# A change to a kernel

A Trainium2 kernel in raw Bass. Each change is traced through the code before it is run; then its result is given, and at the end why.

## The inputs

From the reference program:

~~~python
D_MODEL = 1024
BATCH = 1
SEQ = 256
DEPTH = 2
CHUNK = 64
Q_BLOCK = 128
HEAD_DIM = 64
ATTN_HEADS = D_MODEL // 128
CONV_GROUPS = D_MODEL // 256
HGRN_HEADS = D_MODEL // 256
CONV_WIDTH = 3
ATTN_W = ATTN_HEADS * HEAD_DIM
CONV_C = CONV_GROUPS * HEAD_DIM
HGRN_W = HGRN_HEADS * HEAD_DIM
D_MIX = ATTN_W + CONV_C + HGRN_W
IN_SIZES = (ATTN_W, ATTN_W, ATTN_W, ATTN_HEADS,
            CONV_C, CONV_C, CONV_C,
            HGRN_W, HGRN_W, HGRN_W, HGRN_W)
D_IN = sum(IN_SIZES)
IN_SPLITS = [int(v) for v in np.cumsum(IN_SIZES)[:-1]]
D_FF = (7 * D_MODEL) // 2
N_EXPERTS = 8
TOP_K = 2
N_DENSE = (DEPTH + 1) // 2
N_MOE = DEPTH // 2
EPS = 1e-6
FORGET_BIAS_MEAN = 3.0
MASK_VALUE = -1e30
MASK_LOG_DECAY = -1e4
TINY = 1e-30
GRID_W = 64
A_HEADS = 8
A_KV_HEADS = 2
A_GROUP = A_HEADS // A_KV_HEADS
A_HEAD_DIM = 64
AXIAL_THETA = 10000.0
B_HEADS = 8
B_QK_DIM = 32
B_V_DIM = 2 * B_QK_DIM
B_ROT_DIM = B_QK_DIM // 4
ROPE_THETA = 500000.0
C_HEADS = 8
C_Q_RANK = 384
def setup_inputs(seed=0):
    out = dict(first_inputs(seed))
    for name, value in second_inputs(seed + 1).items():
        if name != "x":
            out[name + "_2"] = value
    return out
def setup_inputs(seed=0):
    import zlib
    import numpy as np
    out = dict(_drawn_inputs(seed))
    spreads = {}
    factors = {'hgrn_lb_logits': 6.948,
     'moe_router_b': 4.407,
     'ln1_g_2': 6.103,
     'a_q_norm_2': 8.0,
     'a_k_norm_2': 8.0,
     'b_lambda_2': 5.302,
     'b_subln_2': 8.0,
     'c_q_norm_2': 8.0,
     'c_kv_norm_2': 8.0,
     'ln2_g_2': 3.248,
     'final_g_2': 2.739}
    for name, (base, spread) in spreads.items():
        noise = np.random.default_rng([zlib.crc32(name.encode()), seed]).standard_normal(out[name].shape)
        drawn = base * np.exp(spread * noise) if base else spread * noise
        out[name] = __import__('jax').numpy.asarray(drawn.astype(out[name].dtype))
    for name, factor in factors.items():
        out[name] = (out[name] * factor).astype(out[name].dtype)
    return out
~~~

## The kernel

This version passes the check below. Parts that the changes do not touch are left out, as marked.

~~~python
import itertools
from contextlib import ExitStack
import numpy as np
import concourse.bass as bass
from concourse import mybir
F32 = mybir.dt.float32
F32R = mybir.dt.float32r
ACT = mybir.ActivationFunctionType
ALU = mybir.AluOpType
AX = mybir.AxisListType.X
P = 128
S = 256
NT = S // P
D = 1024
DK = D // P
DEPTH = 2
HD = 64
NH = 8
SLOT = [0, 2, 1, 3]
# ... lines 20 to 28 left out
LEVELS = 8
# ... lines 30 to 37 left out
QW = NOPE + ROT
# ... lines 39 to 60 left out
TABLES1 = ("tri", "cmask", "bsum", "lmask", "onehot", "lbw")
TABLES2 = ("cosA", "sinA", "rotA", "cosB", "sinB", "rotB", "cosC", "sinC", "rotC", "selC", "selCT")
# ... lines 63 to 68 left out
class Counts:
    def __init__(self):
        self.of = {}
    def next(self, sem, k=1):
        return self.of.setdefault(sem.name, Count()).next(k)
    def now(self, sem):
        return self.of.setdefault(sem.name, Count()).n
class Heads:
    def __init__(self, pair, value, place, dst, keys=S, bias=None, decay=None, less=None):
        self.pair, self.value, self.place, self.dst = pair, value, place, dst
        self.keys, self.bias, self.decay, self.less = keys, bias, decay, less
class Projection:
    def __init__(self, dst, tokens=False, scale=1.0, func=ACT.Copy, then=None, layer=None, wide=None):
        self.dst, self.tokens, self.scale, self.func = dst, tokens, scale, func
        self.then, self.layer, self.wide = then, layer, wide
def build(nc, io):
    ctx = ExitStack()
    with ctx:
        def sem(name):
            return ctx.enter_context(nc.semaphore(name))
        x_loaded, small_loaded, tables_loaded, stored = (
# ... lines 90 to 102 stand in the diff
                             "hn_applied"))
        scored, biased, max_ready, exped, probs_ready, turned, pt_ready, mixed, mixed_out = (
            sem(n) for n in ("scored", "biased", "max_ready", "exped", "probs_ready", "turned", "pt_ready",
# ... lines 106 to 139 left out
        top = (nc.sbuf_base + 63) // 64 * 64
        def at(name, shape, offset, dtype=F32):
            return nc.alloc_sbuf_tensor_at(name, shape, dtype, offset=offset)
# ... lines 143 to 147 left out
        class Region:
            def __init__(self, start):
                self.top = start
            def put(self, name, shape, dtype=F32):
                t = at(name, shape, self.top, dtype)
                self.top += rows(shape)
                return t
        base = Region(top)
# ... lines 156 to 158 left out
        xT = base.put("xT", [P, DK, S])
        slow_raw = at("slow_raw", [P, UNIT], base.top)
        hT = base.put("hT", [P, DK, S])
        at_hhi = base.top
        hhi = base.put("hhi", [P, DK, S], F32R)
        at_hlo = base.top
        hlo = base.put("hlo", [P, DK, S], F32R)
# ... lines 166 to 176 stand in the diff
        selw = base.put("selw", [P, DK, 16])
        stat = base.put("stat", [P, PB, 8])
        overflow = base.put("overflow", [1, 1], mybir.dt.int32)
        arena = base.top
        PS = ctx.enter_context(nc.psum_tensor("PS", [P, 8, 512], F32))
        def banks(b, n):
            return PS[:, b:b + n, :].rearrange("p b c -> p (b c)")
        def pair(t, i):
            return t[:, 2 * i:2 * i + 2, :].rearrange("p t s -> p (t s)")
        def flat(t):
            return t[:].rearrange("p t s -> p (t s)")
        c1 = Region(arena)
        tri = c1.put("tri", [P, NT, S])
        iota = c1.put("iota", [P, P])
        at_moe = c1.top
# ... lines 192 to 198 stand in the diff
        rgs = c1.put("rgs", [P, 2, S])
        rw = Region(c1.top)
        cx = rw.put("cx", [P, 2, S])
# ... lines 202 to 207 left out
        rd = Region(rw.top)
        rk = rd.put("rk", [P, 2, S])
        rkt = rd.put("rkt", [P, NT, S])
# ... lines 211 to 222 stand in the diff
        rh = Region(rd.top)
        qe = [rh.put(f"qe{t}", [P, 2, LEVELS, P]) for t in range(NT)]
        ke = [rh.put(f"ke{t}", [P, 2, LEVELS, P]) for t in range(NT)]
        aT = rh.put("aT", [P, NT, 512])
        aX = hT[:, 2:4, :].rearrange("p t s -> p (t s)")
        am = hT[:, 0:2, :].rearrange("p t s -> p (t s)")
        ry = Region(rw.top)
# ... lines 230 to 249 left out
        r = Region(at_places)
        ohi = r.put("ohi", [P, D], F32R)
        olo = r.put("olo", [P, D], F32R)
        rows_hi_T = at("rows_hi_T", [P, NT, D], at_hhi, F32R)
        rows_lo_T = at("rows_lo_T", [P, NT, D], at_hlo, F32R)
        slots = small[:, 384:400]
# ... lines 256 to 266 stand in the diff
        r = Region(soft)
        chi = r.put("chi", [P, 5, S], F32R)
        clo = r.put("clo", [P, 5, S], F32R)
        r = Region(soft)
        y2hi = r.put("y2hi", [P, 12, S], F32R)
        y2lo = r.put("y2lo", [P, 12, S], F32R)
        r = Region(rp.top)
# ... lines 274 to 310 left out
        def fox_heads(l):
            jobs = []
            for t in range(NT):
                for c in range(2):
                    def head(i, c=c):
                        return 4 * c + SLOT[i]
                    def operands(i, t=t, head=head):
                        h = head(i)
                        lo = HD * (h % 2)
                        return (qkT[lo:lo + HD, h // 2, t * P:(t + 1) * P],
# ... lines 321 to 327 stand in the diff
                        dst=yT[:, 2 * c:2 * c + 2, t * P:(t + 1) * P]))
            return jobs
        def axial_heads():
            jobs = []
            for t in range(NT):
                for c in range(2):
                    def operands(i, t=t, c=c):
                        h, lo = 4 * (i // 2) + 2 * c + i % 2, HD * (i // 2)
                        return qa[lo:lo + HD, h % 4, t * P:(t + 1) * P], qa[lo:lo + HD, 4, :]
                    jobs.append(Heads(operands,
                                      value=lambda i, b: va[:, b, i // 2 * HD:(i // 2 + 1) * HD],
                                      place=lambda i: (HD * (i % 2), i // 2),
                                      dst=y2[:, c:4:2, t * P:(t + 1) * P]))
            return jobs
        def four_heads(t, c, operands, value, y_tiles, less=None):
            return Heads(lambda i: operands(4 * c + SLOT[i], t),
                         value=value and (lambda i, b: value(4 * c + SLOT[i], b)),
                         place=lambda i: (HD * (SLOT[i] % 2), SLOT[i] // 2),
                         dst=y2[:, y_tiles + 2 * c:y_tiles + 2 * c + 2, t * P:(t + 1) * P], less=less)
        def diff_heads():
            jobs = []
            for t in range(NT):
                for c in range(2):
                    for part in range(2):
                        def operands(h, t, part=part):
                            lo = HD * (h % 2) + 32 * part
# ... lines 354 to 371 left out
        def sync_program(sp):
            def load(s):
                if s >= RAW:
                    sp.wait_ge(lo_ready, s - RAW + 1)
                if U_FIRST <= s < U_SECOND:
                    src = io["wm"][MOE_ORDER[s - U_FIRST]]
                else:
                    src = io["ws"][s if s < U_FIRST else s - U_MOE]
                sp.dma_start(raw[s % RAW][:], src).then_inc(raw_landed[s % RAW], 16)
            sp.dma_start(xT[:], io["xT"]).then_inc(x_loaded, 16)
# ... lines 382 to 390 stand in the diff
            sp.wait_ge(expert_added, 4 * NE)
            flag = sp.value_load(overflow[0:1, 0:1], min_val=0, max_val=1)
            with sp.If(flag > 0):
                for r in range(1, ROUNDS):
                    with sp.Fori(0, NE) as e:
                        for i in range(PER_G * GE):
                            n = (r - 1) * U_MOE + i
                            sp.wait_ge(over_used, e * (PER_G * GE) + (n + 1))
                            sp.dma_start(slow_raw[:], io["wm"][bass.ds(e * (PER_G * GE) + i, 1), :, :].rearrange(
                                "a p n -> p (a n)")).then_inc(over_landed, 16)
                sp.wait_ge(over_added, 4 * NE * (ROUNDS - 1))
            for name in TABLES2:
                sp.dma_start(tables[name][:], io[name]).then_inc(tables_loaded, 16)
            for s in range(U_SECOND + RAW, U_ALL):
                load(s)
            for j in range(DK // 2):
                sp.wait_ge(h_scaled, 4 * 8 + j + 1)
                sp.dma_start(io["out"][:, 2 * j:2 * j + 2, :], hT[:, 2 * j:2 * j + 2, :]).then_inc(stored, 16)
            sp.wait_ge(stored, 16 * (DK // 2))
        def scalar_program(act):
# ... lines 411 to 413 left out
            def after(sem, k=1):
                act.wait_ge(sem, C.next(sem, k))
            def step(ins):
                ins.then_inc(act_chain, 1)
                act.wait_ge(act_chain, C.next(act_chain))
            def split_hi(s):
# ... lines 420 to 422 left out
                act.activation(whi[s % SPLIT][:], raw[s % RAW][:], ACT.Copy).then_inc(hi_ready, 1)
# ... lines 424 to 428 left out
            def norm(i, split=True):
                for j in range(DK // 2):
# ... lines 431 to 434 left out
                    act.activation(hT[:, 2 * j:2 * j + 2, :], xT[:, 2 * j:2 * j + 2, :], ACT.Square).then_inc(squared, 1)
                after(summed)
                act.activation(rstd, PS[:, SUMS, 0:S], ACT.Sqrt, bias=epsc[:], scale=1.0 / D).then_inc(rooted, 1)
                for j in range(DK // 2):
                    C.next(h_scaled)
                    if split:
                        act.wait_ge(h_scaled, C.now(h_scaled))
                        act.activation(hhi[:, 2 * j:2 * j + 2, :], hT[:, 2 * j:2 * j + 2, :], ACT.Copy).then_inc(h_hi, 1)
            def out_of(bank, dst, scale=1.0, func=ACT.Copy, wide=None):
                act.wait_ge(unit_used, take())
                src = PS[:, bank, :] if wide is None else PS[:, bank, :].rearrange("p (t c) -> p t c", t=wide)
                act.activation(dst, src, func, scale=scale).then_inc(drained, 1)
# ... lines 447 to 453 left out
            def head_norm(src, nt, rows_, scale, sq):
                act.activation(sq, src, ACT.Square).then_inc(hn_squared, 1)
                fill()
                after(hn_summed)
                act.activation(rs[0:rows_, :], PS[0:rows_, SUMS, 0:S], ACT.Sqrt, bias=epsc[0:rows_, :],
                               scale=scale).then_inc(hn_rooted, 1)
                fill()
            def attention(jobs, pbs, pts, fill_every=1):
# ... lines 462 to 464 left out
                for n in range(len(jobs) + 2):
                    if n < len(jobs):
                        j, pb, b, w = jobs[n], pbs[n % PB], 2 * (n % 2), jobs[n].keys
                        sp = PS[:, b:b + 2, :].rearrange("p b (h k) -> p b h k", h=2)
                        m, z = stat[:, n % PB, 0:4], stat[:, n % PB, 4:8]
                        if n >= PB:
                            act.wait_ge(turned, turned_before + turns[n - PB + (jobs[n - PB].value is None)])
# ... lines 472 to 477 left out
                    if n >= 2 and jobs[n - 2].value:
                        after(mixed)
                        act.activation(jobs[n - 2].dst, PS[:, 6, 0:2 * P].rearrange("p (t q) -> p t q", t=2),
                                       ACT.Copy).then_inc(mixed_out, 1)
# ... lines 482 to 484 left out
                    if 1 <= n <= len(jobs) and jobs[n - 1].value:
# ... lines 486 to 490 left out
                        act.activation(pts[k % 2][:, :, 0:kb, :], tp[:, :, 0:kb, :], ACT.Copy).then_inc(pt_ready, 1)
                        k += 1
            def decays():
                act.wait_ge(drained, C.now(drained))
                act.activation(flat(lf), flat(zf), ACT.Sigmoid).then_inc(z_sigmoid, 1)
                act.activation(flat(rkt), flat(zf), ACT.Sigmoid, scale=-1.0).then_inc(z_sigmoid, 1)
# ... lines 497 to 499 left out
            def first_mixer(l):
# ... lines 501 to 505 left out
                if l == 0:
                    after(lb_shifted)
                    act.activation(lbw[:], lbw[:], ACT.Exp).then_inc(lb_exped, 1)
                z, a, e = (ft[:, i, :].rearrange("p (t h) -> p t h", t=NT) for i in range(3))
                after(flogit_taken)
                step(act.activation(a, z, ACT.Abs))
                step(act.activation(e, a, ACT.Exp, scale=-1.0))
                act.activation(a, e, ACT.Ln, bias=1.0).then_inc(softplus_done, 1)
# ... lines 514 to 520 stand in the diff
                attention(fox_heads(l), pb1, pt1)
                fill(len(fillers))
                after(rk_turned)
                act.activation(flat(rk), PS[:, 6, :], ACT.Copy).then_inc(rk_ready, 1)
# ... lines 525 to 528 left out
                act.activation(aX.rearrange("p (b s) -> p b s", b=2), PS[:, 0:2, 0:2 * P], ACT.Copy).then_inc(cross_taken, 1)
                after(hgrn_done)
                act.activation(pair(yT, 3), PS[:, 5, :], ACT.Copy).then_inc(hgrn_taken, 1)
                after(hgrn_taken)
                act.wait_ge(mixed_out, C.now(mixed_out))
                after(conv_ready)
                head_norm(yT[:], DK, 16, 1.0 / HD, hT[:])
                for j in range(DK // 2):
# ... lines 537 to 539 left out
                    act.activation(yhi[:, 2 * j:2 * j + 2, :], yT[:, 2 * j:2 * j + 2, :], ACT.Copy).then_inc(y_hi, 1)
                for j in range(DK // 2):
                    take()
            def swiglu():
                def up(g):
# ... lines 545 to 549 left out
                    act.activation(ahi[i][:], sil[i][:].rearrange("p (t s) -> p t s", t=2), ACT.Copy).then_inc(ff_hi, 1)
# ... lines 551 to 555 left out
            def routed(r):
                for i in range(16):
                    es, k, b = slice(4 * (i // DK), 4 * (i // DK) + 4), i % DK, i % 4 * 2
                    after(gathered)
                    act.activation(xghi[:, es, k, :], PS[:, b, :].rearrange("p (e s) -> p e s", e=4),
                                   ACT.Copy).then_inc(taken_act, 1)
                after(places_turned)
                act.activation(pm[:].rearrange("p e s -> p (e s)"), banks(0, 4), ACT.Copy).then_inc(places_taken, 1)
# ... lines 564 to 606 left out
            def second_mixer(l):
# ... lines 608 to 641 left out
                for i in range(2):
                    act.wait_ge(unit_used, take())
                    act.activation(qc[0:QW, 4 * i:4 * i + 4, :],
                                   banks(4 + 2 * i, 2).rearrange("p (h s) -> p h s", s=S)[0:QW, :, :], ACT.Copy,
                                   scale=QW ** -0.5).then_inc(drained, 1)
# ... lines 647 to 710 left out
        def vector_program(dve):
# ... lines 712 to 714 left out
            def after(sem, k=1):
                dve.wait_ge(sem, C.next(sem, k))
            def step(ins):
                ins.then_inc(dve_chain, 1)
                dve.wait_ge(dve_chain, C.next(dve_chain))
            def split_lo(s):
                dve.wait_ge(hi_ready, s + 1)
                dve.tensor_tensor(wlo[s % SPLIT][:], raw[s % RAW][:], whi[s % SPLIT][:].bitcast(F32),
                                  ALU.subtract).then_inc(lo_ready, 1)
# ... lines 724 to 728 left out
            def norm(i, split=True):
# ... lines 730 to 732 left out
                for j in range(DK // 2 + 1):
# ... lines 734 to 738 left out
                    if j and split:
                        ts = slice(2 * j - 2, 2 * j)
                        after(h_hi)
                        dve.tensor_tensor(hlo[:, ts, :], hT[:, ts, :], hhi[:, ts, :].bitcast(F32),
                                          ALU.subtract).then_inc(h_ready, 1)
# ... lines 744 to 752 left out
                    if f.then == "conv":
                        short_conv(f.layer)
# ... lines 755 to 761 stand in the diff
                    after(hn_spread)
                    for t in range(t0, min(t0 + 2, nt)):
                        ins = dve.scalar_tensor_tensor(
                            out=dst[:, t, :], in0=dst[:, t, :], scalar=gain(t),
                            in1=PS[:, b, (t - t0) * S:(t - t0 + 1) * S], op0=ALU.mult, op1=ALU.mult)
                    ins.then_inc(hn_applied, 1)
                    C.next(hn_applied)
            def rope(buf, nt, n, which, tmp):
# ... lines 770 to 775 left out
                dve.tensor_tensor(tmp, out[0:n, 0:nt, :], wide(sin), ALU.mult).then_inc(rope_taken, 1)
# ... lines 777 to 780 left out
            def attention(jobs, pbs, fill_every=1):
# ... lines 782 to 784 left out
                for n in range(len(jobs) + 2):
                    if n < len(jobs):
                        j, pb, b, w = jobs[n], pbs[n % PB], 2 * (n % 2), jobs[n].keys
                        sp = PS[:, b:b + 2, :].rearrange("p b (h k) -> p b h k", h=2)
                        m, z = stat[:, n % PB, 0:4], stat[:, n % PB, 4:8]
                        after(scored)
                        if j.bias:
                            if n >= PB:
                                dve.wait_ge(turned, turned_before + turns[n - PB])
                            for i in range(4):
                                col, mask = j.bias(i)
# ... lines 796 to 805 left out
                    if n < len(jobs):
# ... lines 807 to 817 left out
                        if j.value is None:
                            dve.wait_ge(probs_ready, C.now(probs_ready))
            def lower_bounds():
# ... lines 821 to 824 left out
                dve.tensor_tensor(b, b, m, ALU.subtract).then_inc(lb_shifted, 1)
# ... lines 826 to 834 left out
            def short_conv(l):
                w = vec1(l, "conv").rearrange("p (t j) -> p t j", t=2)
                dve.wait_ge(drained, C.now(drained))
# ... lines 838 to 844 left out
                dve.tensor_tensor(pair(yT, 2), flat(cb), flat(cy), ALU.mult).then_inc(conv_ready, 1)
# ... lines 846 to 857 left out
            def first_mixer(l):
# ... lines 859 to 865 left out
                fb = vec1(l, "fbias").unsqueeze(1).to_broadcast([P, NT, NH])
                after(flogit_done)
                dve.tensor_tensor(z, PS[:, 6, 0:NT * NH].rearrange("p (t h) -> p t h", t=NT), fb,
                                  ALU.add).then_inc(flogit_taken, 1)
# ... lines 870 to 877 stand in the diff
                for t in range(NT):
                    if t == 0:
                        decayed(0)
                    for v in range(LEVELS):
                        b = v % 4 * 2
                        after(level_done)
                        mask = lmask[:, v, :].unsqueeze(1).unsqueeze(1).to_broadcast([P, 2, 2, P])
                        dst = aT[:, t, :] if v == 0 else am
                        dve.tensor_tensor(dst.rearrange("p (b g s) -> p b g s", b=2, g=2),
                                          PS[:, b:b + 2, 0:2 * P].rearrange("p b (g s) -> p b g s", g=2), mask,
                                          ALU.mult).then_inc(level_masked, 1)
# ... lines 889 to 896 left out
                dve.wait_ge(hn_applied, C.now(hn_applied))
                dve.tensor_tensor(pair(yT, 3), pair(yT, 3), flat(rgs), ALU.mult).then_inc(y_gated, 1)
                for j in range(DK // 2):
                    ts = slice(2 * j, 2 * j + 2)
                    after(y_hi)
                    dve.tensor_tensor(ylo[:, ts, :], yT[:, ts, :], yhi[:, ts, :].bitcast(F32),
                                      ALU.subtract).then_inc(y_split, 1)
# ... lines 904 to 918 left out
            def swiglu():
                def up(g):
# ... lines 921 to 925 left out
                    dve.tensor_tensor(sil[i][:], sil[i][:], PS[:, 5 + 2 * i, :], ALU.mult).then_inc(act_mult, 1)
                    after(ff_hi)
                    dve.tensor_tensor(alo[i][:], sil[i][:].rearrange("p (t s) -> p t s", t=2),
                                      ahi[i][:].bitcast(F32), ALU.subtract).then_inc(ff_ready, 1)
# ... lines 930 to 1060 left out
            def second_mixer(l):
# ... lines 1062 to 1086 left out
                dve.tensor_tensor(clo[:], cc[:, 0:5, :], chi[:].bitcast(F32), ALU.subtract).then_inc(latent_ready, 1)
# ... lines 1088 to 1094 left out
                for n in range(3):
                    after(y_hi)
                    dve.tensor_tensor(y2lo[:, 4 * n:4 * n + 4, :], y2[:, 4 * n:4 * n + 4, :],
                                      y2hi[:, 4 * n:4 * n + 4, :].bitcast(F32), ALU.subtract).then_inc(y_split, 1)
                for jj in range(2):
                    for n in range(3):
# ... lines 1101 to 1103 left out
                        for i in range(2):
                            dst = pair(mg, 2 * jj + i)
                            dve.tensor_tensor(dst if n == 0 else gs[i][:], pair(sg, 4 * n + 2 * jj + i),
                                              PS[:, b + i, :], ALU.mult).then_inc(gated, 1)
# ... lines 1108 to 1115 left out
                    for i in range(2):
                        after(merged_hi)
                        ts = slice(4 * jj + 2 * i, 4 * jj + 2 * i + 2)
                        dve.tensor_tensor(mlo[:, ts, :], mg[:, ts, :], mhi[:, ts, :].bitcast(F32),
                                          ALU.subtract).then_inc(merged_ready, 1)
                project_to_x()
            def relu_ffn():
                def up(g):
# ... lines 1124 to 1126 left out
                    dve.tensor_tensor(rl[i][:], rl[i][:], rl[i][:], ALU.mult).then_inc(relu_squared, 1)
                    after(ff_hi)
                    dve.tensor_tensor(blo[i][:], rl[i][:].rearrange("p (t s) -> p t s", t=2),
                                      bhi[i][:].bitcast(F32), ALU.subtract).then_inc(ff_ready, 1)
# ... lines 1131 to 1137 left out
            dve.memset(ones[:], 1.0).then_inc(consts_set, 1)
            dve.memset(epsc[:], EPS).then_inc(consts_set, 1)
            after(x_loaded, 32)
            split_lo(0)
# ... lines 1142 to 1147 stand in the diff
            norm(2)
            first_mixer(1)
            norm(3, split=False)
# ... lines 1151 to 1156 left out
                for r in range(1, ROUNDS):
                    over_round(r)
            for l in range(DEPTH):
# ... lines 1160 to 1165 stand in the diff
            norm(8, split=False)
        def tensor_program(pe):
            C = Counts()
# ... lines 1169 to 1172 left out
            def after(sem, k=1):
                pe.wait_ge(sem, C.next(sem, k))
            def empty(b, n, sem):
                emptied[b:b + n] = [(sem, C.next(sem))] * n
            def claim(b, n=1):
                for sem, value in dict.fromkeys(x for x in emptied[b:b + n] if x):
                    pe.wait_ge(sem, value)
                emptied[b:b + n] = [None] * n
            def mm(out, a, b, start, stop):
                return pe.matmul(out, a, b, start=start, stop=stop, skip_group_check=True)
# ... lines 1183 to 1235 left out
            def head_norm(nt, sel_of, selT_of, rows_, sq, banks4):
                fill()
                claim(SUMS)
                after(hn_squared)
                for t in range(nt):
                    ins = mm(PS[0:rows_, SUMS, 0:S], sel_of(t), sq[:, t, :], t == 0, t == nt - 1)
                ins.then_inc(hn_summed, 1)
                empty(SUMS, 1, hn_rooted)
                fill()
                after(hn_inverse)
                for t0 in range(0, nt, 2):
# ... lines 1247 to 1253 stand in the diff
                out = banks(0, (nt + 1) // 2).rearrange("p (t s) -> p t s", s=S)
                for t in range(nt):
                    ins = mm(out[0:n, t, :], tables["rot" + which][0:n, 0:n], buf[:, t, :], True, True)
# ... lines 1257 to 1259 left out
            def attention(jobs, pbs, pts, fill_every=1):
                before = C.now(probs_ready)
                C.next(probs_ready, len(jobs))
                turns = weighs = 0
                for n in range(len(jobs) + 2):
                    if n < len(jobs):
# ... lines 1266 to 1276 stand in the diff
                            C.next(exped)
                        else:
                            empty(b, 2, exped)
                    if n >= 2 and jobs[n - 2].value:
                        j, pt = jobs[n - 2], pts[weighs % 2]
# ... lines 1282 to 1292 stand in the diff
                        fill()
                    if 1 <= n <= len(jobs) and jobs[n - 1].value:
                        j = jobs[n - 1]
                        buf = pbs[(n - 1 - (j.less is not None)) % PB]
# ... lines 1297 to 1305 left out
            def first_mixer(l):
# ... lines 1307 to 1310 left out
                    unit_tok(4 + i, hhi, hlo)
                    empty(4 + i, 1, drained)
# ... lines 1313 to 1318 stand in the diff
                for t in range(NT):
                    for k in range(DK):
                        ins = mm(PS[:, 6, t * NH:(t + 1) * NH], hT[:, k, t * P:(t + 1) * P], wf[:, k, :],
                                 k == 0, k == DK - 1)
                ins.then_inc(flogit_done, 1)
                empty(6, 1, flogit_taken)
                claim(6)
                claim(7)
                after(lsf_ready)
                for t in range(NT):
                    for b in range(t + 1):
                        mm(PS[:, 6, t * NH:(t + 1) * NH], tri[:, b, t * P:(t + 1) * P], lsf[:, b, :], b == 0, b == t)
# ... lines 1331 to 1341 stand in the diff
                claim(6)
                after(decays_ready)
                kp = PS[:, 6, :].rearrange("p (g s) -> p g s", g=2)
                for g in range(2):
                    for t in range(NT):
                        ins = pe.transpose(kp[:, g, t * P:(t + 1) * P], rkt[:, t, g * P:(g + 1) * P], ident[:])
# ... lines 1348 to 1357 left out
                for t in range(NT):
                    after(decayed_ready)
                    for v in range(LEVELS):
                        b = v % 4 * 2
                        claim(b, 2)
                        for h in range(4):
                            lo, g = HD * (h % 2), h // 2
# ... lines 1365 to 1371 left out
                for h in range(4):
                    lo, g = HD * (h % 2), h // 2
# ... lines 1374 to 1379 left out
                pe.wait_ge(cross_taken, C.now(cross_taken))
                for h in range(4):
                    lo = HD * (h % 2)
                    for t in range(NT):
                        out = PS[lo:lo + HD, 5, (h // 2) * S + t * P:(h // 2) * S + (t + 1) * P]
                        hs = slice((h % 2 * 2 + h // 2) * P, (h % 2 * 2 + h // 2 + 1) * P)
                        vs = slice(h * HD, (h + 1) * HD)
                        if t:
                            mm(out, ri[:, 0, vs], aX[:, hs], True, False)
                        ins = mm(out, ri[:, t, vs], aT[:, t, hs], t == 0, True)
                ins.then_inc(hgrn_done, 1)
                empty(5, 1, hgrn_taken)
                head_norm(DK, lambda t: selw[:, t, :], lambda t: selT[:, t, :], 16, hT, [4, 5])
                split_in_pairs(y_split)
                project_to_x(yhi, ylo)
            def project_to_x(hi, lo):
                for j in range(DK // 2):
                    unit_T(j, hi, lo)
# ... lines 1398 to 1428 left out
            def router():
# ... lines 1430 to 1432 left out
                pe.wait_ge(h_scaled, C.now(h_scaled))
# ... lines 1434 to 1494 left out
            def experts():
# ... lines 1496 to 1532 left out
                for n in range(1, NG):
                    up(n)
                    if n % GE == 1 and n > 1:
                        pe.wait_ge(out_lo, C.now(out_lo))
# ... lines 1537 to 1544 left out
                pe.wait_ge(out_lo, C.now(out_lo))
# ... lines 1546 to 1575 left out
                    pe.wait_ge(over_added, e * 4 + ((r - 1) * NE * 4 + 4))
            def second_mixer(l):
                for i in range(3):
                    unit_T(4 + i % 2, hhi, hlo)
                    empty(4 + i % 2, 1, drained)
                fillers.extend(waiting_projections2())
                head_norm(5, lambda t: selw[:, t, :], lambda t: selT[:, t, :], 16, hT, [4, 5])
                qa_done = C.now(hn_applied)
                fill()
                claim(0, 3)
                pe.wait_ge(hn_applied, qa_done)
                rope(qa[:, 0:5, :], 5, P, "A")
                after(rope_done)
                claim(4)
                for t in range(NT):
                    ins = pe.transpose(PS[:, 4, t * P:(t + 1) * P], qa[:, 5, t * P:(t + 1) * P], ident[:])
                ins.then_inc(va_turned, 1)
                empty(4, 1, va_ready)
                pe.wait_ge(va_ready, C.now(va_ready))
                attention(axial_heads(), pb2, pt2)
                fill(max(0, len(fillers) - 15))
                qkb_done = C.now(drained)
                fill()
                claim(0, 4)
                pe.wait_ge(drained, qkb_done)
                rope(qkb[:], 8, P, "B")
                after(rope_done)
# ... lines 1603 to 1609 stand in the diff
                C.next(rope_done)
                fill(len(fillers))
                after(latent_ready)
# ... lines 1613 to 1680 left out
                    over_round(r)
            emptied[0:8] = [None] * 8
            for l in range(DEPTH):
# ... lines 1684 to 1689 stand in the diff
            norm(8, split=False)
        with nc.Block() as block:
            block.sync(sync_program)
# ... lines 1693 to 1695 left out
def constants():
# ... lines 1697 to 1702 left out
    bsum = np.zeros((P, NT, LEVELS, P), f)
    lmask = np.zeros((P, LEVELS, P), f)
# ... lines 1705 to 1727 left out
    row, col = angles(pos // 64, 32, 10000.0), angles(pos % 64, 32, 10000.0)
# ... lines 1729 to 1731 left out
    for which, (n, sp) in spans.items():
# ... lines 1733 to 1742 left out
    selw = np.zeros((P, DK, 16), f)
# ... lines 1744 to 1760 left out
def pack(inp):
# ... lines 1762 to 1798 left out
    two = lambda v: np.concatenate([v, v])[:, None]
# ... lines 1800 to 1807 left out
    v2 = []
# ... lines 1809 to 1821 left out
def kernel(**inputs):
# ... lines 1823 to 1826 left out
    io = {k: nc.dram_tensor(f"in_{k}", a.shape, F32, kind="ExternalInput").ap() for k, a in arrays.items()}
    io["out"] = nc.dram_tensor("out_T", (P, DK, S), F32, kind="ExternalOutput").ap()
# ... lines 1829 to 1832 left out
~~~

## The check

Each version is built for the chip and then run in the instruction-level simulator with its race detector on. The run must end, and the outputs must be finite and agree with the reference within bounds. A version can fail by a data race, a semaphore race, a deadlock, NaN or inf, wrong values, a read of memory that it has not written, or a refusal by the build. The simulator fills memory that was never written with NaN and refuses most reads of bytes that still belong to an earlier tile.

## Change 1, to the kernel above

~~~diff
--- before.py
+++ after.py
@@ -90,13 +90,13 @@
             sem(n) for n in ("x_loaded", "small_loaded", "tables_loaded", "out_stored"))
         raw_landed = [sem(f"raw_landed{i}") for i in range(RAW)]
         hi_ready, lo_ready, unit_used = sem("hi_ready"), sem("lo_ready"), sem("unit_used")
-        consts_set, act_chain, dve_chain = sem("consts_set"), sem("act_chain"), sem("dve_chain")
+        selectors_cast, consts_set, act_chain, dve_chain = sem("selectors_cast"), sem("consts_set"), sem("act_chain"), sem("dve_chain")
         squared, summed, rooted = sem("squared"), sem("summed"), sem("rooted")
         h_scaled, h_hi, h_ready, x_added = sem("h_scaled"), sem("h_hi"), sem("h_ready"), sem("x_added")
         drained = sem("projection_drained")
-        flogit_done, flogit_taken, softplus_done, lsf_ready, dcum_done, decay_taken = (
+        flogit_done, flogit_taken, softplus_done, lsf_ready, dcum_done, decay_taken, decay_rest = (
             sem(n) for n in ("flogit_done", "flogit_taken", "softplus_done", "lsf_ready", "dcum_done",
-                             "decay_taken"))
+                             "decay_taken", "decay_rest"))
         lb_shifted, lb_exped = sem("lb_shifted"), sem("lb_exped")
         hn_squared, hn_summed, hn_rooted, hn_inverse, hn_spread, hn_applied = (
             sem(n) for n in ("hn_squared", "hn_summed", "hn_rooted", "hn_inverse", "hn_spread",
@@ -166,11 +166,13 @@
         v1 = base.put("v1", [P, DEPTH, V1N])
         v2 = base.put("v2", [P, DEPTH, V2N])
         vx = base.put("vx", [P, 8 + 64 + 8 + 64])
-        selT = base.put("selT", [16, DK, P])
+        selT = base.put("selT", [16, DK, P], F32R)
         ident = base.put("ident", [P, P])
         ones = base.put("ones", [P, P])
         epsc = base.put("epsc", [P, 1])
         rs = base.put("rs", [16, S])
+        rs_hi = at("rs_hi", [16, S], base.top, F32R)
+        rs_lo = at("rs_lo", [16, S], base.top + 4 * S, F32R)
         small = base.put("small", [P, 512])
         rstd = small[:, 0:S]
         qs1 = base.put("qs1", [P, 1])
@@ -192,7 +194,7 @@
         cmask = c1.put("cmask", [P, NT, S])
         bsum = c1.put("bsum", [P, NT, LEVELS * P])
         lmask = c1.put("lmask", [P, LEVELS, P])
-        onehot = c1.put("onehot", [NH, NH, P])
+        onehot = c1.put("onehot", [NH, NH, P], F32R)
         lbw = c1.put("lbw", [P, DEPTH, S])
         lbl = c1.put("lbl", [P, DEPTH, S])
         yT = c1.put("yT", [P, DK, S])
@@ -211,12 +213,16 @@
         lf = rd.put("lf", [P, NT, S])
         lf2 = rd.put("lf2", [P, NT, S])
         cy = rd.put("cy", [P, 2, S])
+        r = Region(rd.top)
+        selT_in = r.put("selT_in", [16, DK, P])
+        onehot_in = r.put("onehot_in", [NH, NH, P])
         ra = Region(rd.top)
         pb1 = [ra.put(f"pb1{i}", [P, 4, S]) for i in range(PB)]
         pt1 = [ra.put(f"pt1{i}", [P, 4, NT, P]) for i in range(2)]
         qkT = ra.put("qkT", [P, 8, S])
         vtok = ra.put("vtok", [P, NT, 512])
-        nd = ra.put("nd", [NH, S])
+        nd_hi = ra.put("nd_hi", [NH, S], F32R)
+        nd_lo = ra.put("nd_lo", [NH, S], F32R)
         lsf = ra.put("lsf", [P, NT, NH])
         dq = ra.put("dq", [P, NT, NH])
         ft = ra.put("ft", [P, 3, NT * NH])
@@ -256,11 +262,13 @@
         gates = small[:, 32:48]
         gsl = small[:, 400:408]
         c2 = Region(arena)
-        tables = {n: c2.put(n, io[n].shape) for n in TABLES2}
+        tables = {n: c2.put(n, io[n].shape) for n in TABLES2[:-1]}
+        selCT = c2.put("selCT", io["selCT"].shape, F32R)
         nlam = c2.put("nlam", [P, 4])
         y2 = c2.put("y2", [P, 12, S])
         sg = c2.put("sg", [P, 24, S])
         soft = c2.top
+        tables["selCT"] = at("selCT_in", io["selCT"].shape, soft)
         rp = Region(soft)
         pb2 = [rp.put(f"pb2{i}", [P, 4, S]) for i in range(PB)]
         pt2 = [rp.put(f"pt2{i}", [P, 4, NT, P]) for i in range(2)]
@@ -321,7 +329,7 @@
                                 qkT[lo:lo + HD, 4 + h // 2, 0:(t + 1) * P])
                     jobs.append(Heads(
                         operands, keys=(t + 1) * P,
-                        decay=lambda i, t=t, head=head: (onehot[:, head(i), :], nd[:, 0:(t + 1) * P]),
+                        decay=lambda i, nd, t=t, head=head: (onehot[:, head(i), :], nd[:, 0:(t + 1) * P]),
                         bias=lambda i, t=t, head=head: (dq[:, t, head(i):head(i) + 1], cmask[:, t, 0:(t + 1) * P]),
                         value=lambda i, b, head=head: vtok[:, b, head(i) * HD:(head(i) + 1) * HD],
                         place=lambda i: (HD * (SLOT[i] % 2), SLOT[i] // 2),
@@ -382,9 +390,9 @@
             sp.dma_start(v1[:], io["v1"]).then_inc(x_loaded, 16)
             load(0)
             load(1)
-            for name, t in (("v2", v2), ("vx", vx), ("selT", selT), ("ident", ident), ("selw", selw), ("iota", iota)):
+            for name, t in (("v2", v2), ("vx", vx), ("selT", selT_in), ("ident", ident), ("selw", selw), ("iota", iota)):
                 sp.dma_start(t[:], io[name]).then_inc(small_loaded, 16)
-            for name, t in zip(TABLES1, (tri, cmask, bsum, lmask, onehot, lbw)):
+            for name, t in zip(TABLES1, (tri, cmask, bsum, lmask, onehot_in, lbw)):
                 sp.dma_start(t[:], io[name]).then_inc(small_loaded, 16)
             for s in range(2, U_SECOND + RAW):
                 load(s)
@@ -514,7 +522,7 @@
                 after(dcum_done)
                 act.activation(dq[:], PS[:, 6, 0:NT * NH].rearrange("p (t h) -> p t h", t=NT),
                                ACT.Copy).then_inc(decay_taken, 1)
-                act.activation(nd[:], PS[0:NH, 7, 0:S], ACT.Copy, scale=-1.0).then_inc(decay_taken, 1)
+                act.activation(nd_hi[:], PS[0:NH, 7, 0:S], ACT.Copy, scale=-1.0).then_inc(decay_taken, 1)
                 act.wait_ge(drained, C.now(drained))
                 head_norm(qkT[:], 8, 16, 1.0 / HD, hT[:])
                 C.next(hn_applied, 4)
@@ -755,7 +763,10 @@
             def head_norm(dst, nt, rows_, gain, banks4):
                 fill()
                 after(hn_rooted)
-                dve.reciprocal(rs[0:rows_, :], rs[0:rows_, :]).then_inc(hn_inverse, 1)
+                step(dve.reciprocal(rs[0:rows_, :], rs[0:rows_, :]))
+                step(dve.tensor_copy(rs_hi[0:rows_, :], rs[0:rows_, :]))
+                dve.tensor_tensor(rs_lo[0:rows_, :], rs[0:rows_, :], rs_hi[0:rows_, :].bitcast(F32),
+                                  ALU.subtract).then_inc(hn_inverse, 1)
                 fill()
                 for t0 in range(0, nt, 2):
                     b = banks4[(t0 // 2) % len(banks4)]
@@ -870,8 +881,10 @@
                 after(softplus_done)
                 dve.scalar_tensor_tensor(out=lsf[:], in0=z, scalar=0.0, in1=a, op0=ALU.min,
                                          op1=ALU.subtract).then_inc(lsf_ready, 1)
+                after(decay_taken, 2)
+                dve.scalar_tensor_tensor(out=nd_lo[:], in0=PS[0:NH, 7, 0:S], scalar=-1.0, in1=nd_hi[:].bitcast(F32),
+                                         op0=ALU.mult, op1=ALU.subtract).then_inc(decay_rest, 1)
                 head_norm(qkT, 8, 16, lambda t: qs1[:] if t < 4 else vec1(l, "kg"), [4, 5])
-                after(decay_taken, 2)
                 attention(fox_heads(l), pb1)
                 fill(len(fillers))
                 after(rk_ready)
@@ -1142,6 +1155,8 @@
             split_lo(1)
             norm(0)
             after(small_loaded, 16 * 12)
+            dve.tensor_copy(selT[:], selT_in[:])
+            dve.tensor_copy(onehot[:], onehot_in[:]).then_inc(selectors_cast, 1)
             first_mixer(0)
             norm(1)
             swiglu()
@@ -1160,6 +1175,7 @@
                 norm(4 + 2 * l)
                 if l == 0:
                     after(tables_loaded, 16 * len(TABLES2))
+                    dve.tensor_copy(selCT[:], tables["selCT"][:]).then_inc(selectors_cast, 1)
                 second_mixer(l)
                 norm(5 + 2 * l)
                 relu_ffn()
@@ -1247,7 +1263,9 @@
                     b = banks4[(t0 // 2) % len(banks4)]
                     claim(b)
                     for t in range(t0, min(t0 + 2, nt)):
-                        ins = mm(PS[:, b, (t - t0) * S:(t - t0 + 1) * S], selT_of(t), rs[0:rows_, :], True, True)
+                        out = PS[:, b, (t - t0) * S:(t - t0 + 1) * S]
+                        mm(out, selT_of(t), rs_hi[0:rows_, :], True, False)
+                        ins = mm(out, selT_of(t), rs_lo[0:rows_, :], False, True)
                     ins.then_inc(hn_spread, 1)
                     empty(b, 1, hn_applied)
             def rope(buf, nt, n, which):
@@ -1266,11 +1284,13 @@
                         j, b, w = jobs[n], 2 * (n % 2), jobs[n].keys
                         sp = PS[:, b:b + 2, :].rearrange("p b (h k) -> p b h k", h=2)
                         claim(b, 2)
-                        for i in range(4):
-                            out = sp[:, i // 2, i % 2, 0:w]
-                            ins = mm(out, *j.pair(i), True, j.decay is None)
-                            if j.decay:
-                                ins = mm(out, *j.decay(i), False, True)
+                        for i in (0, 2, 1, 3):
+                            ins = mm(sp[:, i // 2, i % 2, 0:w], *j.pair(i), i % 2 == 0, j.decay is None)
+                        if j.decay:
+                            for i in range(4):
+                                out = sp[:, i // 2, i % 2, 0:w]
+                                mm(out, *j.decay(i, nd_hi), False, False)
+                                ins = mm(out, *j.decay(i, nd_lo), False, True)
                         ins.then_inc(scored, 1)
                         if j.bias:
                             empty(b, 2, biased)
@@ -1282,11 +1302,14 @@
                         weighs += 1
                         claim(6)
                         after(pt_ready)
-                        for i in range(4):
-                            lo, col = j.place(i)
+                        low, high = (sorted((i for i in range(4) if j.place(i)[0] == lo), key=lambda i: j.place(i)[1])
+                                     for lo in (0, HD))
+                        for two in zip(low, high):
                             for b in range(j.keys // P):
-                                ins = mm(PS[lo:lo + HD, 6, col * P:(col + 1) * P], j.value(i, b), pt[:, i, b, :],
-                                         b == 0, b == j.keys // P - 1)
+                                for i in two:
+                                    lo, col = j.place(i)
+                                    ins = mm(PS[lo:lo + HD, 6, col * P:(col + 1) * P], j.value(i, b), pt[:, i, b, :],
+                                             b == 0, b == j.keys // P - 1)
                         ins.then_inc(mixed, 1)
                         empty(6, 1, mixed_out)
                     if n % fill_every == 0:
@@ -1313,6 +1336,7 @@
                 fillers.extend(waiting_projections1(l))
                 if l == 0:
                     after(small_loaded, 16 * 12)
+                    after(selectors_cast)
                 wf = vec1(l, "wf").rearrange("p (k h) -> p k h", k=DK)
                 claim(6)
                 pe.wait_ge(h_scaled, C.now(h_scaled))
@@ -1331,11 +1355,11 @@
                 for b in range(NT):
                     ins = mm(PS[0:NH, 7, 0:S], lsf[:, b, :], tri[:, b, :], b == 0, b == NT - 1)
                 ins.then_inc(dcum_done, 1)
+                empty(6, 1, decay_taken)
                 C.next(decay_taken)
-                empty(6, 2, decay_taken)
-                decay_taken_now = C.now(decay_taken)
+                empty(7, 1, decay_rest)
                 head_norm(8, lambda t: selw[:, t, :], lambda t: selT[:, t, :], 16, hT, [4, 5])
-                pe.wait_ge(decay_taken, decay_taken_now)
+                pe.wait_ge(decay_rest, C.now(decay_rest))
                 pe.wait_ge(hn_applied, C.now(hn_applied))
                 attention(fox_heads(l), pb1, pt1)
                 fill(len(fillers))
@@ -1603,7 +1627,7 @@
                 attention(diff_heads(), pb2, pt2, fill_every=2)
                 head_norm(4, lambda t: selw[:, t, :], lambda t: selT[:, t, :], 16, hT, [4, 5])
                 fill(max(0, len(fillers) - 12))
-                head_norm(5, lambda t: tables["selC"][:, t, :], lambda t: tables["selCT"][:, t, :], 16, hT, [4, 5])
+                head_norm(5, lambda t: tables["selC"][:, t, :], lambda t: selCT[:, t, :], 16, hT, [4, 5])
                 fill()
                 claim(0, 1)
                 rope(cc[0:QW, 5:6, :], 1, QW, "C")
@@ -1684,6 +1708,7 @@
                 norm(4 + 2 * l)
                 if l == 0:
                     after(tables_loaded, 16 * len(TABLES2))
+                    after(selectors_cast)
                 second_mixer(l)
                 norm(5 + 2 * l)
                 relu_ffn()
~~~

### Trace

1. Hunks in order.
 - Semaphores: `selectors_cast` and `decay_rest` are new.
 - `selT` becomes F32R. `rs_hi` and `rs_lo` are placed at `base.top` and `base.top + 4 * S`, and `small` is put there next.
 - `onehot` becomes F32R.
 - `selT_in` and `onehot_in` sit at `rd.top`. `nd` becomes `nd_hi` and `nd_lo`.
 - `selCT` becomes an F32R tensor, and `tables["selCT"]` moves to `soft`.
 - The `decay` lambda takes `nd`.
 - The SP loads go to the `_in` tensors.
 - ACT writes `nd_hi` from bank 7.
 - DVE `head_norm` gains two `step`s and a subtract.
 - DVE writes `nd_lo` before `head_norm`, and the `decay_taken` wait moves up.
 - DVE casts occur at two places.
 - PE spreads with a hi and a lo matmul.
 - PE scores run in the order 0, 2, 1, 3 with new start flags. Decay comes in two parts.
 - PE value matmuls interleave low and high partitions in bank 6.
 - PE waits: `selectors_cast` twice, and `decay_rest`. `empty` is split over banks 6 and 7.

2. `selectors_cast` counts. DVE increments once after the `onehot` copy and once after the `selCT` copy (`l == 0`), so the total is 2. PE calls `after(selectors_cast)` in `first_mixer` under `l == 0` (value 1) and before `second_mixer` under `l == 0` (value 2). The counts match. The copy to `selT` carries no increment of its own. Is it covered? It precedes the `onehot` copy on the same engine, and the Trainium skill (PSUM page) calls the VectorE queue strict FIFO. The Vector page adds that the next op does not start until the pipe empties unless it is not held. That page's warning is about a dependent read by the next op; these two copies touch disjoint buffers, and the reader is PE behind the later copy's semaphore. Closed by `.then_inc(selectors_cast, 1)` on the later copy.

3. Who writes the `_in` tensors? SP writes `selT_in` and `onehot_in` among 12 DMAs on `small_loaded`, and DVE waits `16 * 12` = 192 before the copies. Sizes per partition: 8·128·4 = 4096 bytes each, 8192 together from `rd.top`. These bytes are also `pb1` (4096 bytes each) and `qe0` (2·8·128·4 = 8192). Could ACT write there before DVE has cast? ACT first writes `pb1` inside attention, where DVE does `after(scored)` and `max_ready` comes from DVE, past the cast. `qe0` comes later still. `qkT` and `vtok`, which early projections might drain into, start after all `pb1` and `pt1` buffers, beyond 8192 bytes. The `zf` placement is left out. The printed `rd`, `ra` and `rh` lists do not contain it in this range. This closes on the printed lines.

4. `selCT`. `TABLES2[:-1]` drops exactly `"selCT"`, and the SP loop still finds `tables["selCT"]`, now at `soft`. The DMA follows `sp.wait_ge(expert_added, 4 * NE)` and, for overflow, `over_added`, as its sibling tables do. DVE copies after `tables_loaded, 16 * len(TABLES2)`. The overlapping users include `pb2`, `chi` and `y2hi`. `pb2` is first written in attention after DVE has passed the cast, and `chi` and `y2hi` come later. The PE user, `selCT[:, t, :]`, is behind value 2. Closed.

5. Does `rs_hi` over `small` clobber something live? `rs_hi` is `small[0:16, 0:256]`, overlapping `rstd`. `rs_lo` is `small[0:16, 256:512]`, overlapping `slots` and `gsl`. `rstd` is read in `norm` before `h_scaled` completes, and each `head_norm` runs inside a mixer, after its norm. The next norm rewrites `rstd` only after `summed`, which PE issues after the spread matmuls that read `rs_hi`; the Trainium skill (TensorE page) states that matmuls complete in program order. `slots`, `gates` and `gsl` belong to routing, between `first_mixer(1)` and `norm(4)`, where no `head_norm` runs. Other uses of `small` are left out.

6. DVE `head_norm` chain: reciprocal in place, wait, copy to `rs_hi`, wait, subtract into `rs_lo`, `hn_inverse`. Both read-after-write pairs have a `dve_chain` wait, as the DRAIN warning demands. Can ACT overwrite `rs` for the next head norm while DVE reads? ACT waits `hn_summed`, which PE raises only after passing the previous `after(hn_inverse)`. Closed. The spread is `mm(..., rs_hi, True, False)` then `mm(..., rs_lo, False, True)`. For the second half of the bank, the start at `t0 + 1` clears bits of a finished first half, and data stays. Both operands are F32R with 16 rows.

7. Decay in banks 6 and 7. PE: `empty(6, 1, decay_taken)` records value 1 for layer 0, the following `C.next` brings it to 2, and `empty(7, 1, decay_rest)` records 1. ACT increments first for `dq` (bank 6) and then for `nd_hi` (bank 7), so value 1 means bank 6 has been read. DVE waits 2, then reads bank 7 and `nd_hi`, then raises `decay_rest`. ACT and DVE reads of bank 7 are therefore ordered, and PE cannot reclaim 7 before DVE is done. Layer 1 gives 3, 4 and 2.
 Is there a cycle? DVE now blocks on `decay_taken` before the fill in `head_norm`. ACT reaches `after(dcum_done)` directly after `softplus_done`, and PE raises `dcum_done` after `lsf_ready`, which DVE has already raised, with no `fill()` in the printed stretch. No cycle shows.

8. `nd_lo` = PS·(−1) − `nd_hi`, with `nd_hi` = rounded −PS, so the sum is −PS. There is one PSUM and one SBUF tensor input, which is legal. PE waits `decay_rest`, which transitively covers `nd_hi`. `dq` and the bias reads on DVE are covered by the earlier wait of 2. The removed later wait leaves nothing exposed.

9. Scores. For `n = 0`, `b = 0`: i=0 goes to bank 0 columns 0.. with start True. i=2 goes to bank 1 with start True. i=1 goes to bank 0 columns 256.. with start False, and i=3 to bank 1 columns 256.. with start False. Does i=1 add to stale data? The start of i=0 cleared the whole bank over all four quadrants (128 output rows), so bits at columns 256.. are clear and i=1 overwrites (PSUM page rule, disjoint columns). Then decay hi and lo add to all four with start False, and no start intervenes. A middle job, `n = 1`, uses banks 2 and 3 identically. The last job is the same; without decay, `ins` is i=3 with stop True.
 Row tiles: `SLOT` puts heads 0 and 2 (rows 0..63) in bank b and heads 1 and 3 (rows 64..127) in bank b+1, so adjacent matmuls from different row tiles hit different banks. Decay 0 follows pair 3 but writes bank b. Decay 2 writes bank b+1 from row 0 after pair 3 with row 64 wrote it, with four decay matmuls between; the PSUM page's collision is between row tiles of one tiling mode, and these two have K = 8 and K = 64.

10. Values. Fox: `place` gives i=0 (0,0), 1 (0,1), 2 (64,0), 3 (64,1); `low` = [0,1], `high` = [2,3]. Trips: b=0 starts head 0 on quadrants 0–1 and head 2 on quadrants 2–3; b=1 adds to both. Then heads 1 and 3 start, clearing only bits of finished groups. Axial gives `low` = [0,2], `high` = [1,3], with the same result. `sorted` consumes its generator inside each `lo` iteration, so late binding does no harm. All writes precede the last instruction's `mixed`.

11. Lambda arity: `decay(i, nd, t=t, head=head)` is called as `j.decay(i, nd_hi)`. Growth is one 1 KiB buffer in `ra`; the total cannot be formed. Precision: selectors are one-hot and hi plus lo keeps nearly all of fp32, so values should hold.

12. Weighing: no fault was found. The riskiest access is the start-False score matmul into columns 256.., closed by `i % 2 == 0` starting each bank first over all 128 partitions. Next is `rs_hi` over `small`, where some users are left out. The forecast is that the version passes.

Verdict before the run: it passes the check (chance of passing: 86 in 100).

### Result

The version passed the check. It also gave the right result on a Trainium2 chip.

## Why change 1 passed

A near version read memory that it had not written, or went out of bounds:

~~~text
RuntimeError: Attempt to read data for sbuf tensor selT_r_67 (id: 24) accessed memory that's potentially conflicting with
  - selT_68 (line 142, 
~~~

From that version to this one (the hunks that bear on the fault; 4 others are left out):

~~~diff
--- before.py
+++ after.py
@@ -91,5 +91,5 @@
         raw_landed = [sem(f"raw_landed{i}") for i in range(RAW)]
         hi_ready, lo_ready, unit_used = sem("hi_ready"), sem("lo_ready"), sem("unit_used")
-        consts_set, act_chain, dve_chain = sem("consts_set"), sem("act_chain"), sem("dve_chain")
+        selectors_cast, consts_set, act_chain, dve_chain = sem("selectors_cast"), sem("consts_set"), sem("act_chain"), sem("dve_chain")
         squared, summed, rooted = sem("squared"), sem("summed"), sem("rooted")
         h_scaled, h_hi, h_ready, x_added = sem("h_scaled"), sem("h_hi"), sem("h_ready"), sem("x_added")
@@ -167,6 +167,5 @@
         v2 = base.put("v2", [P, DEPTH, V2N])
         vx = base.put("vx", [P, 8 + 64 + 8 + 64])
-        selT_r = at("selT_r", [16, DK, P], base.top, F32R)
-        selT = base.put("selT", [16, DK, P])
+        selT = base.put("selT", [16, DK, P], F32R)
         ident = base.put("ident", [P, P])
         ones = base.put("ones", [P, P])
@@ -196,6 +195,5 @@
         bsum = c1.put("bsum", [P, NT, LEVELS * P])
         lmask = c1.put("lmask", [P, LEVELS, P])
-        onehot_r = at("onehot_r", [NH, NH, P], c1.top, F32R)
-        onehot = c1.put("onehot", [NH, NH, P])
+        onehot = c1.put("onehot", [NH, NH, P], F32R)
         lbw = c1.put("lbw", [P, DEPTH, S])
         lbl = c1.put("lbl", [P, DEPTH, S])
@@ -216,4 +214,7 @@
         lf2 = rd.put("lf2", [P, NT, S])
         cy = rd.put("cy", [P, 2, S])
+        r = Region(rd.top)
+        selT_in = r.put("selT_in", [16, DK, P])
+        onehot_in = r.put("onehot_in", [NH, NH, P])
         ra = Region(rd.top)
         pb1 = [ra.put(f"pb1{i}", [P, 4, S]) for i in range(PB)]
@@ -263,10 +264,10 @@
         c2 = Region(arena)
         tables = {n: c2.put(n, io[n].shape) for n in TABLES2[:-1]}
-        selCT_r = at("selCT_r", io["selCT"].shape, c2.top, F32R)
-        tables["selCT"] = c2.put("selCT", io["selCT"].shape)
+        selCT = c2.put("selCT", io["selCT"].shape, F32R)
         nlam = c2.put("nlam", [P, 4])
         y2 = c2.put("y2", [P, 12, S])
         sg = c2.put("sg", [P, 24, S])
         soft = c2.top
+        tables["selCT"] = at("selCT_in", io["selCT"].shape, soft)
         rp = Region(soft)
         pb2 = [rp.put(f"pb2{i}", [P, 4, S]) for i in range(PB)]
@@ -390,7 +391,7 @@
             load(0)
             load(1)
-            for name, t in (("v2", v2), ("vx", vx), ("selT", selT), ("ident", ident), ("selw", selw), ("iota", iota)):
+            for name, t in (("v2", v2), ("vx", vx), ("selT", selT_in), ("ident", ident), ("selw", selw), ("iota", iota)):
                 sp.dma_start(t[:], io[name]).then_inc(small_loaded, 16)
-            for name, t in zip(TABLES1, (tri, cmask, bsum, lmask, onehot, lbw)):
+            for name, t in zip(TABLES1, (tri, cmask, bsum, lmask, onehot_in, lbw)):
                 sp.dma_start(t[:], io[name]).then_inc(small_loaded, 16)
             for s in range(2, U_SECOND + RAW):
@@ -1155,4 +1156,6 @@
             norm(0)
             after(small_loaded, 16 * 12)
+            dve.tensor_copy(selT[:], selT_in[:])
+            dve.tensor_copy(onehot[:], onehot_in[:]).then_inc(selectors_cast, 1)
             first_mixer(0)
             norm(1)
@@ -1173,4 +1176,5 @@
                 if l == 0:
                     after(tables_loaded, 16 * len(TABLES2))
+                    dve.tensor_copy(selCT[:], tables["selCT"][:]).then_inc(selectors_cast, 1)
                 second_mixer(l)
                 norm(5 + 2 * l)
@@ -1333,4 +1337,5 @@
                 if l == 0:
                     after(small_loaded, 16 * 12)
+                    after(selectors_cast)
                 wf = vec1(l, "wf").rearrange("p (k h) -> p k h", k=DK)
                 claim(6)
@@ -1354,5 +1359,5 @@
                 C.next(decay_taken)
                 empty(7, 1, decay_rest)
-                head_norm(8, lambda t: selw[:, t, :], lambda t: selT_r[:, t, :], 16, hT, [4, 5])
+                head_norm(8, lambda t: selw[:, t, :], lambda t: selT[:, t, :], 16, hT, [4, 5])
                 pe.wait_ge(decay_rest, C.now(decay_rest))
                 pe.wait_ge(hn_applied, C.now(hn_applied))
@@ -1704,4 +1709,5 @@
                 if l == 0:
                     after(tables_loaded, 16 * len(TABLES2))
+                    after(selectors_cast)
                 second_mixer(l)
                 norm(5 + 2 * l)
~~~

The change could most easily have broken where the selectors become F32R operands. The passing version loads `selT_in` and `onehot_in` by DMA. VectorE then writes the F32R tensors with `dve.tensor_copy(selT[:], selT_in[:])` and the `onehot` copy. PE waits at `after(selectors_cast)` before reading either, and `selCT` gets the same treatment from `tables["selCT"]`. The bytes PE reads are therefore written under the very name it reads.

The near version placed `selT_r = at("selT_r", [16, DK, P], base.top, F32R)` over `selT`, and the DMA wrote only `selT`. PE's spread matmul then read `selT_r`, which no printed line writes under that name. The message names the two tensors: a read of sbuf tensor `selT_r_67` is "potentially conflicting with" `selT_68`. `onehot_r` over `onehot` and `selCT_r` over `selCT` had the same form, though no run reports them.

The deciding rule comes from the check and the message: most reads through one tensor of bytes that still belong to another are refused, PE's matmul read of `selT_r` among them. Whether the aliased fp32 bytes would give right sums on a chip is not run.

The trace in hindsight. The forecast was right. Steps 2, 3 and 4 decided it: they name the writer of each staging tensor, the casts, and the PE waits with values 1 and 2. Recounted and holding: 8192 staged bytes, `decay_taken` 1 and 2 then 3 and 4, and four decay matmuls between pair 3 and decay 2. Step 10 calls the job indices heads: with `SLOT = [0, 2, 1, 3]`, its "head 2" is i=2, which is head 1, and its "heads 1 and 3" are i=1 and i=3, which are heads 2 and 3. Its "b=1 adds to both" holds in the fox jobs only for t=1, where `keys` is 256. Step 2 leans on queue order for the `selT` copy, but both copies start at partition 0, so the hold rule adds no order. The first PE read of `selT` also sits behind `after(hn_inverse)`, raised several VectorE instructions later. Steps 3 and 5 rest partly on left-out lines (`zf`, other users of `small`), and step 11 formed no space total. The simulator pass shows no fault from these on the paths it ran, and the chip run gave right values.

To carry over. When matmul operands change to F32R, check for each selector that some instruction writes the F32R tensor under the name the matmul reads, and that PE waits for that write; such a matmul's read of the DMA's bytes through an overlay of another name, with no write under that name, is refused by the simulator.
